# A change to a kernel

A Trainium2 kernel in raw Bass. Each change is traced through the code before it is run; then its result is given, and at the end why.

## The inputs

From the reference program:

~~~python
D_MODEL = 1024
BATCH = 1
SEQ = 256
DEPTH = 1
HEAD_DIM = 64
MOBA_HEADS = 8
MOBA_BLOCK = 256
MOBA_TOPK = 3
MOBA_Q_CHUNK = 16
SWA_Q_HEADS = 8
SWA_KV_HEADS = 2
SWA_WINDOW = 128
MEM_LEN = 256
XATTN_HEADS = 4
XATTN_HEAD_DIM = 128
N_GROUPS = 4
EXPERTS_PER_GROUP = 8
EXPERT_TOPK = 2
D_EXPERT = 256
RMS_EPS = 1e-6
NEG = -1e30
MOBA_WIDTH = MOBA_HEADS * HEAD_DIM
SWA_Q_WIDTH = SWA_Q_HEADS * HEAD_DIM
SWA_KV_WIDTH = SWA_KV_HEADS * HEAD_DIM
IN_SPLITS = (MOBA_WIDTH, MOBA_WIDTH, MOBA_WIDTH,
             SWA_Q_WIDTH, SWA_KV_WIDTH, SWA_KV_WIDTH,
             D_MODEL, D_MODEL)
IN_WIDTH = sum(IN_SPLITS)
kernel_name = "hybrid_moba_swa_gated_hiermoe"
_drawn_inputs = setup_inputs
def setup_inputs(seed: int = 0) -> dict:
    key = jax.random.key(seed)
    ks = jax.random.split(key, 24)
    L, D = DEPTH, D_MODEL
    f32 = jnp.float32
    nrm = lambda k, shape, fan_in: jax.random.normal(k, shape, f32) * (fan_in ** -0.5)
    gain = lambda k, shape: 1.0 + 0.02 * jax.random.normal(k, shape, f32)
    return {
        "x": jax.random.normal(ks[0], (BATCH, SEQ, D), f32),
        "mem": jax.random.normal(ks[1], (BATCH, MEM_LEN, D), f32),
        "mix_norm_g": gain(ks[2], (L, D)),
        "w_in": nrm(ks[3], (L, D, IN_WIDTH), D),
        "moba_out_w": nrm(ks[4], (L, MOBA_WIDTH, D), MOBA_WIDTH),
        "swa_out_w": nrm(ks[5], (L, SWA_Q_WIDTH, D), SWA_Q_WIDTH),
        "swa_sinks": 0.5 * jax.random.normal(ks[6], (L, SWA_Q_HEADS), f32),
        "mix_out_w": nrm(ks[7], (L, D, D), D),
        "xattn_norm_g": gain(ks[8], (L, D)),
        "mem_norm_g": gain(ks[9], (L, D)),
        "xattn_wq": nrm(ks[10], (L, D, XATTN_HEADS * XATTN_HEAD_DIM), D),
        "xattn_wkv": nrm(ks[11], (L, D, 2 * XATTN_HEADS * XATTN_HEAD_DIM), D),
        "xattn_wo": nrm(ks[12], (L, XATTN_HEADS * XATTN_HEAD_DIM, D), XATTN_HEADS * XATTN_HEAD_DIM),
        "ffn_norm_g": gain(ks[13], (L, D)),
        "router_group_w": nrm(ks[14], (L, D, N_GROUPS), D),
        "router_group_b": 0.01 * jax.random.normal(ks[15], (L, N_GROUPS), f32),
        "router_expert_w": nrm(ks[16], (L, D, N_GROUPS * EXPERTS_PER_GROUP), D),
        "router_expert_b": 0.01 * jax.random.normal(ks[17], (L, N_GROUPS * EXPERTS_PER_GROUP), f32),
        "expert_w_gate": nrm(ks[18], (L, N_GROUPS, EXPERTS_PER_GROUP, D, D_EXPERT), D),
        "expert_w_up": nrm(ks[19], (L, N_GROUPS, EXPERTS_PER_GROUP, D, D_EXPERT), D),
        "expert_w_down": nrm(ks[20], (L, N_GROUPS, EXPERTS_PER_GROUP, D_EXPERT, D), D_EXPERT),
        "final_norm_g": gain(ks[21], (D,)),
    }
def setup_inputs(seed=0):
    import zlib
    import numpy as np
    out = dict(_drawn_inputs(seed))
    spreads = {}
    factors = {'xattn_norm_g': 8.0,
     'mem_norm_g': 8.0,
     'router_group_b': 200.0,
     'router_expert_b': 42.488,
     'final_norm_g': 20.814,
     'ffn_norm_g': 8.0}
    for name, (base, spread) in spreads.items():
        noise = np.random.default_rng([zlib.crc32(name.encode()), seed]).standard_normal(out[name].shape)
        drawn = base * np.exp(spread * noise) if base else spread * noise
        out[name] = __import__('jax').numpy.asarray(drawn.astype(out[name].dtype))
    for name, factor in factors.items():
        out[name] = (out[name] * factor).astype(out[name].dtype)
    return out
~~~

## The kernel

This version passes the check below. Parts that the changes do not touch are left out, as marked.

~~~python
from contextlib import ExitStack
import concourse.bass as bass
from concourse import mybir
P = 128
def hybrid_layer(nc, x, mem, mix_norm_g, w_in, moba_out_w, swa_out_w, swa_sinks, mix_out_w, xattn_norm_g,
                 mem_norm_g, xattn_wq, xattn_wkv, xattn_wo, ffn_norm_g, router_group_w, router_group_b,
                 router_expert_w, router_expert_b, expert_w_gate, expert_w_up, expert_w_down,
                 final_norm_g, out):
    F32, F32R = mybir.dt.float32, mybir.dt.float32r
    I32, U32 = mybir.dt.int32, mybir.dt.uint32
    ALU, ACT, AX = mybir.AluOpType, mybir.ActivationFunctionType, mybir.AxisListType
    T, D = x.shape[1], x.shape[2]
    TT, KD = T // P, D // P
    HD, HEADS, WINDOW = 64, 8, 128
    PAIRS = HEADS // 2
    XH = 4
    XSCALE = float(P) ** -0.5
    NG, EPG = expert_w_gate.shape[1], expert_w_gate.shape[2]
    NE, FE = NG * EPG, expert_w_gate.shape[4]
    KF = FE // P
    WIN = 32
    QE = P // WIN
    QUADS = NE // QE
    ROUNDS = T // WIN
    EPS, NEG, BIG = 1e-6, -1e30, -3e38
    UNLISTED = 1000
    CW = 256
    HK = 4
    SK = T + WINDOW
# ... lines 30 to 36 left out
    def both_halves(w, col):
        return [w[:, h * HK:(h + 1) * HK, col:col + CW] for h in range(2)]
# ... lines 39 to 52 left out
    NC, NH = len(kinds), len(halves)
    at = {k: kinds.index(k) for k in kinds}
    last = {k: NC - 1 - kinds[::-1].index(k) for k in kinds}
    ON_DVE = {"merge": 1, "mix": 1, "xo": 2}
    def evac_count(c):
        if kinds[c] in ON_DVE:
            return sum(ON_DVE.get(k, 0) for k in kinds[:c + 1])
        return sum(k not in ON_DVE for k in kinds[:c + 1])
    NW, NS = 3, 3
    GU_CHUNKS, MOE_CHUNKS = KD, KD + KF * 2
    BODY_QUADS = 4
    BODIES, BODY_CHUNKS = QUADS // BODY_QUADS, BODY_QUADS * MOE_CHUNKS
    SLOTS = 22
    def slot_of_chunk(i):
        return i % SLOTS
    def loads_of_slot(s):
        return sum(slot_of_chunk(i) == s for i in range(BODY_CHUNKS))
    def landed(i, body):
        s = slot_of_chunk(i)
        nth = sum(slot_of_chunk(n) == s for n in range(i))
        return body * (32 * loads_of_slot(s)) + 32 * (nth + 1)
    def previous_user(i):
        users = [n for n in range(BODY_CHUNKS) if slot_of_chunk(n) == slot_of_chunk(i)]
        return users[users.index(i) - 1] if users.index(i) else users[-1] - BODY_CHUNKS
    RUN = 4
    KH = KD // RUN
# ... lines 79 to 82 left out
    with ctx:
        place = [(nc.sbuf_base + 63) // 64 * 64]
        def region(nbytes):
            place[0] += nbytes
            assert place[0] <= nc.sbuf_usable_end
            return place[0] - nbytes
        def sb(name, shape, dt, offset=None):
            n = 4
            for s in shape[1:]:
                n *= s
            offset = region((n + 31) // 32 * 32) if offset is None else offset
            return nc.alloc_sbuf_tensor_at(name, shape, dt, offset=offset)
        slot_at = [region(8192) for _ in range(11)]
        mem_raw = sb("mem_raw", [P, TT, D], F32, slot_at[8])
        mixT_hi = sb("mixT_hi", [P, 2 * PAIRS, T], F32R, slot_at[9])
        mixT_lo = sb("mixT_lo", [P, 2 * PAIRS, T], F32R, slot_at[10])
        w_at = region(NW * HK * CW * 4)
        w_raw = sb("w_raw", [P, NW, HK, CW], F32, w_at)
        w_hi = sb("w_hi", [P, NS, HK, CW], F32R)
        w_lo = sb("w_lo", [P, NS, HK, CW], F32R)
        xres = sb("xres", [P, TT, D], F32)
        xn_at = region(8192)
        xn = sb("xn", [P, TT, D], F32, xn_at)
        r1 = region(16384)
        hT_hi = sb("hT_hi", [P, KD, T], F32R, r1)
        hT_lo = sb("hT_lo", [P, KD, T], F32R, r1 + 8192)
        mgT_hi = sb("mgT_hi", [P, KD, T], F32R, r1)
        mgT_lo = sb("mgT_lo", [P, KD, T], F32R, r1 + 8192)
        h2T_hi = sb("h2T_hi", [P, KD, T], F32R, slot_at[9])
        h2T_lo = sb("h2T_lo", [P, KD, T], F32R, slot_at[10])
# ... lines 113 to 131 left out
        sc_at = region(6144 + 3072)
        scores = sb("scores", [P, 2, 2, SK], F32, sc_at)
        probT = sb("probT", [P, 2, SK], F32, sc_at + 6144)
        g_rows = sb("g_rows", [4 * KD, P], F32, sc_at)
        xprob = sb("xprob", [P, XH, TT, T], F32, sc_at)
        h3T = sb("h3T", [P, KD, T], F32, sc_at)
        ones_r = sb("ones_r", [P, P], F32R, sc_at + 8192)
        below_r = sb("below_r", [P, P], F32R, sc_at + 8192 + 512)
        slot_at += [xn_at, sc_at]
        slots = [sb(f"moe_slot{s}", [P, 2048], F32, a) for s, a in enumerate(slot_at)]
        assert len(slots) == SLOTS
        moe_x = sb("moe_x", [P, KD, P], F32, r1 + 8192)
        sel = sb("sel", [P, TT, QE, WIN], F32, r1 + 12288)
        sel_norm = sb("sel_norm", [P, TT, QE, WIN], F32, sc_at + 8192)
        selw = sb("selw", [P, TT, QE, WIN], F32, r1 + 13312)
        selwT = sb("selwT", [P, T], F32, r1 + 14336)
        silu_g = sb("silu_g", [P, FE], F32, r1 + 15360)
        hid = sb("hid", [P, FE], F32, r2 + 16384)
        hidT = sb("hidT", [P, KF, P], F32, r2 + 17408)
        fin_g = sb("fin_g", [P, D], F32, slot_at[10])
        rt = w_at
        def small(name, shape, dt=F32):
            nonlocal rt
            n = 4
            for s in shape[1:]:
                n *= s
            rt += (n + 31) // 32 * 32
            assert rt <= w_at + HK * CW * 4
            return nc.alloc_sbuf_tensor_at(name, shape, dt, offset=rt - (n + 31) // 32 * 32)
# ... lines 161 to 173 left out
        cmax, over, nover = small("cmax", [P, 1]), small("over", [P, 8]), small("nover", [P, 1])
        trips = small("trips", [P, 1], I32)
        ident = sb("ident", [P, P], F32)
# ... lines 177 to 190 left out
        mean_sq = sb("mean_sq", [P, 4 + 1, TT, 2], F32)
        mean_eps, rnorm = (sb(n, [P, 4 + 1, TT], F32) for n in ("mean_eps", "rnorm"))
# ... lines 193 to 199 left out
        PJ, SC, PT, PO = ([ctx.enter_context(nc.psum_tensor(f"{n}{i}", [P, 512], F32)) for i in range(2)]
                          for n in ("proj", "score", "probt", "attno"))
        LOGIT, LISTED, COUNTS = SC[0], SC[1], SC[0]
        ACC = ((PO[0], PJ[1]), (PO[1], PT[1]))
        HID_T, SEL_T = PT[0][:, 0:KF * P], SC[1][:, 0:T]
        NT_BANKS = (PT[0], PT[1], SC[0], SC[1])
        NT_BANKS3 = (SC[0], SC[1], PT[1], PO[1])
        def sem(name):
            return ctx.enter_context(nc.semaphore(name))
        x_in = [sem(f"x_in{t}") for t in range(TT)]
        mem_in, gain_in, small_in, wr_in, fin_in, gm_in = (
            sem(n) for n in ("mem_in", "gain_in", "small_in", "wr_in", "fin_in", "gm_in"))
# ... lines 212 to 218 left out
        sq_done, ms_done, rs_done, xn_done, x0n_done = (
            sem(n) for n in ("sq_done", "ms_done", "rs_done", "xn_done", "x0n_done"))
# ... lines 221 to 230 left out
        h3_act, h3_dve, r_ew, r_weight, r_posm, r_slots, w_step, logits_ps = (
            sem(n) for n in ("h3_act", "h3_dve", "r_ew", "r_weight", "r_posm", "r_slots", "w_step", "logits_ps"))
        r_step, r_top, r_exp, r_mask, pos_ps, trips_set = (
            sem(n) for n in ("r_step", "r_top", "r_exp", "r_mask", "pos_ps", "trips_set"))
        sel_made, gather_ps, moe_x_sb, selT_ps, selT_sb, chunk_used, silu_done, hid_done = (
            sem(n) for n in ("sel_made", "gather_ps", "moe_x_sb", "selT_ps", "selT_sb", "chunk_used",
                             "silu_done", "hid_done"))
        hidT_ps, hidT_sb, y_act, y_dve, y0_ps = (
            sem(n) for n in ("hidT_ps", "hidT_sb", "y_act", "y_dve", "y0_ps"))
        slots_moved = sem("slots_moved")
        back_ps = [[sem(f"back_ps{t}{half}") for half in range(2)] for t in range(TT)]
        fin_xg, fin_act, fin_dve, out_done = (sem(n) for n in ("fin_xg", "fin_act", "fin_dve", "out_done"))
        block = ctx.enter_context(nc.Block())
        MEM_NORM, X2_NORM, X3_NORM = 1, 2, 3
        V1 = last["vx"]
        def sq_count(n, t):
            return 2 * n + t + 1 if n in (0, MEM_NORM) else 4 + 4 * (n - X2_NORM) + 3 + t
        STEPS = HEADS + 3
        FIRST_UNDER = 6
        XS_BANKS = (SC[0], SC[1], PO[0], PO[1])
        UNITS = 2 * PAIRS
        def s_max_count(j):
            return 2 * min(j + 1, PAIRS) + 4 * max(j + 1 - PAIRS, 0)
        def s_exp_count(j):
            return 4 * min(j + 1, PAIRS) + 5 * max(j + 1 - PAIRS, 0)
        @block.sync
        def _(sp):
            for t in range(TT):
                sp.dma_start(xres[:, t], x[0, t * P:(t + 1) * P, :]).then_inc(x_in[t], 16)
            for i, g in enumerate((mix_norm_g, mem_norm_g, xattn_norm_g, ffn_norm_g)):
                sp.dma_start(g_rows[i * KD:(i + 1) * KD, :], g[0].rearrange("(k p) -> k p", p=P)).then_inc(gain_in, 16)
            def load_half(g):
                if g >= NW:
                    sp.wait_ge(lo_done, g - NW + 1)
                sp.dma_start(w_raw[:, g % NW], halves[g]).then_inc(w_in_sem[g % NW], 16)
            def load_experts(i, body):
                q, c = divmod(i, MOE_CHUNKS)
                s, e0 = slot_of_chunk(i), (body * BODY_QUADS + q) * QE
                if c < GU_CHUNKS:
                    kh, e = divmod(c, QE)
                    dst = slots[s][:].rearrange("p (j n) -> p j n", j=2)
                    sp.dma_start(dst[:, 0:1], wg_v[kh, :, bass.ds(e0 + e, 1), :]).then_inc(moe_in[s], 16)
                    sp.dma_start(dst[:, 1:2], wu_v[kh, :, bass.ds(e0 + e, 1), :]).then_inc(moe_in[s], 16)
                else:
                    kt, pair = divmod(c - GU_CHUNKS, 2)
                    dst = slots[s][:].rearrange("p (e d) -> p e d", e=2)
                    for i in range(2):
                        sp.dma_start(dst[:, i:i + 1], wd_v[kt, :, bass.ds(e0 + 2 * pair + i, 1), :])\
                            .then_inc(moe_in[s], 16)
            for g in range(NW):
                load_half(g)
            sp.dma_start(gains_moe[:], ffn_norm_g[0].rearrange("(h p r) -> p h r", p=P, r=RUN)).then_inc(gm_in, 16)
            sp.dma_start(mem_raw[:], mem[0].rearrange("(t p) d -> p t d", p=P)).then_inc(mem_in, 16)
            sp.dma_start(wr[:, :, 0:NG], router_group_w[0].rearrange("(k p) n -> p k n", p=P)).then_inc(wr_in, 16)
# ... lines 285 to 309 left out
            load_experts(15, 0)
            sp.wait_ge(half_done, NH - 1)
            load_experts(16, 0)
            sp.wait_ge(half_done, NH)
            for i in range(17, 20):
                load_experts(i, 0)
            sp.wait_ge(sq_done, sq_count(X3_NORM, TT - 1))
            load_experts(20, 0)
            sp.wait_ge(logits_ps, 1)
            load_experts(21, 0)
            for i in range(SLOTS, BODY_CHUNKS):
                sp.wait_ge(chunk_used, previous_user(i) + 1)
                load_experts(i, 0)
            sp.wait_ge(trips_set, 1)
            total = sp.value_load(trips[0:1, 0:1], min_val=BODIES, max_val=BODIES * ROUNDS)
# ... lines 325 to 329 left out
            sp.dma_start(fin_g[:], final_norm_g.rearrange("(a n) -> a n", a=1).broadcast_to([P, D]))\
                .then_inc(fin_in, 16)
            for t in range(TT):
                for half, scaled in ((1, fin_dve), (0, fin_act)):
                    cols = slice(half * 512, (half + 1) * 512)
                    sp.wait_ge(scaled, t + 1)
                    sp.dma_start(out[0, t * P:(t + 1) * P, cols], xres[:, t, cols]).then_inc(out_done, 16)
            sp.wait_ge(out_done, 16 * 2 * TT)
        @block.gpsimd
        def _(pool):
            pool.memset(ident[:], 0.0).then_inc(c_misc, 1)
            pool.memset(mean_sq[:], 0.0)
            pool.memset(ones[:], 1.0).then_inc(c_ones, 1)
# ... lines 343 to 346 left out
            for kind in range(2):
                pool.iota(dist[:, kind, 0:P], [[1, P]], base=0, channel_multiplier=-1,
                          allow_small_or_imprecise_dtypes=True).then_inc(c_misc, 1)
                pool.iota(dist[:, kind, P:SK], [[1, T]], base=-P, channel_multiplier=-1,
                          allow_small_or_imprecise_dtypes=True).then_inc(c_misc, 1)
            pool.wait_ge(c_misc, 6)
            for kind in range(2):
# ... lines 354 to 360 left out
            pool.iota(iota_e[:], [[1, NE]], base=0, channel_multiplier=0,
                      allow_small_or_imprecise_dtypes=True).then_inc(c_misc, 1)
            pool.iota(iota_rw[:], [[WIN, ROUNDS]], base=UNLISTED, channel_multiplier=0,
                      allow_small_or_imprecise_dtypes=True).then_inc(c_misc, 1)
            pool.wait_ge(c_ones, 1)
            pool.affine_select(out=below[:], in_=ones[:], compare_op=ALU.is_gt, fill=0.0, base=0,
                               pattern=[[1, P]], channel_multiplier=-1).then_inc(c_misc, 1)
            def inverse_root(n):
                for t in range(TT):
                    pool.wait_ge(ms_done, 2 * n + t + 1)
                    pool.tensor_tensor(rnorm[:, n, t:t + 1], mean_eps[:, n, t:t + 1], mhalf[:, 0:1], ALU.pow)\
                        .then_inc(rs_done, 1)
# ... lines 373 to 396 left out
            def then(op):
                nonlocal written
                op.then_inc(w_step, 1)
                written += 1
                pool.wait_ge(w_step, written)
# ... lines 402 to 411 left out
        def _(act):
# ... lines 413 to 417 left out
            act.dma_start(br[:, NG:NG + NE], router_expert_b).then_inc(small_in, 16)
            def squares(n, src, t, half, junk=xn):
                cols = slice(half * 512, (half + 1) * 512)
                act.activation(junk[:, t, cols], src, ACT.Square, scale=float(D) ** -0.5,
                               accum_out=mean_sq[:, n, t, half:half + 1]).then_inc(sq_done, 1)
            def whole_squares(n, rows, t):
                act.activation(xn[:, t], rows[:, t], ACT.Square, scale=float(D) ** -0.5,
                               accum_out=mean_sq[:, n, t, 0:1]).then_inc(sq_done, 1)
            def row_squares(n, rows, t, half):
                squares(n, rows[:, t, half * 512:(half + 1) * 512], t, half)
            def unit_hi(n, hi, u):
                act.wait_ge(nt_ps, 4 * n + u + 1)
                for i in range(2):
                    k = 2 * u + i
                    op = act.activation(hi[:, k], NT_BANKS[u][:, i * T:(i + 1) * T], ACT.Copy,
                                        scale=gains[:, n, k:k + 1])
                op.then_inc(nt_hi, 1)
            def split_hi(g):
                if g >= NH:
                    return
                act.wait_ge(w_in_sem[g % NW], 16 * (g // NW + 1))
                if g >= NS:
                    act.wait_ge(half_done, g - NS + 1)
                act.activation(w_hi[:, g % NS], w_raw[:, g % NW], ACT.Copy).then_inc(hi_done, 1)
            def evacuate(c):
                k, i, src = kinds[c], kinds[:c].count(kinds[c]), PJ[c % 2]
# ... lines 444 to 469 left out
            def exponentials(j):
                b = j % 2
                act.wait_ge(s_max, s_max_count(j))
                for tt in range(TT):
                    cols = slice(0, P) if tt == 0 else slice(P, SK)
                    for hh in range(2):
                        i = 2 * tt + hh
                        act.activation(scores[:, b, hh, cols], scores[:, b, hh, cols], ACT.Exp,
                                       bias=nmax[:, b, tt, hh:hh + 1], accum_out=rsum[:, b, i:i + 1]).then_inc(s_exp, 1)
                if j >= PAIRS:
                    act.activation(sink_exp[:, b], sink_arg[:, b], ACT.Exp).then_inc(s_exp, 1)
            def prob_out(j):
                act.wait_ge(pt_ps, j + 1)
                if j:
                    act.wait_ge(pv_ps, j)
                for hh in range(2):
                    act.activation(probT[:, hh], PT[hh][:, 0:SK], ACT.Copy).then_inc(pt_sb, 1)
            def mix_out_hi(j):
                act.wait_ge(pv_ps, j + 1)
                act.activation(mixT_hi[:, j], PO[j % 2][:, 0:T], ACT.Copy).then_inc(mix_hi, 1)
            for t in range(TT):
                act.wait_ge(x_in[t], 16)
                whole_squares(0, xres, t)
            act.wait_ge(rs_done, 1)
            act.activation(xn[:, 0], xres[:, 0], ACT.Copy, scale=rnorm[:, 0, 0:1]).then_inc(x0n_done, 1)
            split_hi(0)
            act.wait_ge(c_gain, 1)
# ... lines 497 to 520 left out
            def sigmoids(m):
                for g in (0, KD):
                    act.activation(gates[:, g + 2 * m:g + 2 * m + 2], gates[:, g + 2 * m:g + 2 * m + 2],
                                   ACT.Sigmoid).then_inc(sig_done, 1)
# ... lines 525 to 529 left out
            def merged_hi(m):
                act.wait_ge(mg_sum, m + 1)
                act.activation(mgT_hi[:, 2 * m:2 * m + 2], gates[:, 2 * m:2 * m + 2], ACT.Copy).then_inc(mg_hi, 1)
            for m in range(4):
                c = at["merge"] + m
# ... lines 535 to 540 left out
            def step(c):
                split_hi(2 * c + 2)
                split_hi(2 * c + 3)
                if kinds[c] not in ON_DVE:
                    evacuate(c)
# ... lines 546 to 564 left out
            def xexponentials(h):
                act.wait_ge(xs_max, 2 * h + 2)
                for tt in range(TT):
                    act.activation(xprob[:, h, tt], XS_BANKS[h][:, tt * T:(tt + 1) * T], ACT.Exp,
                                   scale=xscale[:, tt:tt + 1], bias=xnmax[:, h, tt:tt + 1],
                                   accum_out=xsum[:, h, tt:tt + 1]).then_inc(xs_exp, 1)
            xexponentials(0)
            split_hi(2 * V1 + 2)
# ... lines 573 to 577 left out
            def ox_out_hi(h):
                act.wait_ge(xpv_ps, h + 1)
                act.activation(oxT_hi[:, h], PO[h % 2][:, 0:T], ACT.Copy).then_inc(ox_hi, 1)
            for h in range(XH):
                if h % 2 == 0:
                    act.wait_ge(xpt_ps, h + 1)
                    if h:
                        act.wait_ge(xpv_ps, h - 1)
                    act.activation(xpT[:, 0], PT[0][:], ACT.Copy).then_inc(xpt_act, 1)
                if h:
                    ox_out_hi(h - 1)
# ... lines 589 to 591 left out
            def h3_out(u):
                act.wait_ge(nt_ps, 4 * X3_NORM + u + 1)
                act.activation(h3T[:, 2 * u:2 * u + 2], NT_BANKS3[u][:].rearrange("p (k q) -> p k q", k=2),
                               ACT.Copy).then_inc(h3_act, 1)
            h3_out(0)
            act.wait_ge(ev_dve, evac_count(NC - 1) - 2)
            for t in range(TT):
                row_squares(X3_NORM, xres, t, 0)
            h3_out(2)
            act.wait_ge(ev_dve, evac_count(NC - 1))
            for t in range(TT):
                row_squares(X3_NORM, xres, t, 1)
            for t in range(TT):
                act.wait_ge(r_top, t + 1)
                act.activation(g_exp[:, t], g_log[:, t, 0:NG], ACT.Exp, bias=g_neg[:, t:t + 1],
                               accum_out=g_sum[:, t:t + 1]).then_inc(r_exp, 1)
            for t in range(TT):
                act.wait_ge(r_top, TT + t + 1)
                act.activation(e2[:, t:t + 1], e_top[:, t, 1:2], ACT.Exp, bias=e_neg[:, t:t + 1]).then_inc(r_exp, 1)
            act.wait_ge(trips_set, 1)
            total = act.value_load(trips[0:1, 0:1], min_val=BODIES, max_val=BODIES * ROUNDS)
            with act.Fori(0, total) as body:
                for q in range(BODY_QUADS):
# ... lines 615 to 619 left out
                        .then_inc(hidT_sb, 1)
                    act.wait_ge(y0_ps, n + 1)
                    act.activation(y_sb[:, 0:512], SC[0][:], ACT.Copy).then_inc(y_act, 1)
            for half in range(2):
                for t in range(TT):
                    act.wait_ge(back_ps[t][half], total * BODY_QUADS)
                    squares(4, ACC[t][half][:], t, half, xres)
            for t in range(TT):
                act.wait_ge(fin_xg, t + 1)
                act.wait_ge(rs_done, 2 * 4 + t + 1)
                act.activation(xres[:, t, 0:512], moe_x[:, 4 * t:4 * t + 4].rearrange("p k s -> p (k s)"), ACT.Copy,
                               scale=rnorm[:, 4, t:t + 1]).then_inc(fin_act, 1)
        @block.vector
        def _(dve):
            def means(n, t):
                dve.wait_ge(sq_done, sq_count(n, t))
                dve.tensor_scalar(mean_eps[:, n, t:t + 1], mean_sq[:, n, t, 0:1], mean_sq[:, n, t, 1:2], EPS,
                                  ALU.add, ALU.add).then_inc(ms_done, 1)
            def normalise(n, src, tiles=range(TT)):
                for t in range(TT):
                    means(n, t)
                for t in tiles:
                    dve.wait_ge(rs_done, 2 * n + t + 1)
                    dve.tensor_scalar(xn[:, t], src[:, t], rnorm[:, n, t:t + 1], None, ALU.mult).then_inc(xn_done, 1)
            def unit_lo(n, hi, lo, u):
                dve.wait_ge(nt_hi, 4 * n + u + 1)
                for i in range(2):
                    k = 2 * u + i
                    op = dve.scalar_tensor_tensor(out=lo[:, k], in0=NT_BANKS[u][:, i * T:(i + 1) * T],
                                                  scalar=gains[:, n, k:k + 1], in1=hi[:, k].bitcast(F32),
                                                  op0=ALU.mult, op1=ALU.subtract)
                op.then_inc(nt_lo, 1)
            def split_lo(g):
                if g >= NH:
                    return
                dve.wait_ge(hi_done, g + 1)
                dve.tensor_tensor(w_lo[:, g % NS], w_raw[:, g % NW], w_hi[:, g % NS].bitcast(F32), ALU.subtract)\
                    .then_inc(lo_done, 1)
            def bias_and_max(j):
# ... lines 659 to 662 left out
                for hh in range(2):
                    h = 2 * (j % PAIRS) + hh
                    dve.scalar_tensor_tensor(out=scores[:, b, hh], in0=dist[:, int(swa)], scalar=2.0 ** -(h + 1),
                                             in1=SC[hh][:, 0:SK], op0=ALU.mult, op1=ALU.add).then_inc(s_bias, 1)
                dve.wait_ge(s_bias, 2 * j + 2)
                for tt in range(TT):
                    cols = slice(0, P) if tt == 0 else slice(P, SK)
                    dve.tensor_reduce(nmax[:, b, tt], scores[:, b, :, cols], axis=AX.X, op=ALU.max,
                                      negate=True).then_inc(s_max, 1)
                if swa:
                    h = 2 * (j % PAIRS)
# ... lines 674 to 682 left out
            def inverse_sums(j):
                b = j % 2
                dve.wait_ge(s_exp, s_exp_count(j))
                if j >= PAIRS:
                    dve.tensor_tensor(rsum[:, b], rsum[:, b], sink_exp[:, b], ALU.add).then_inc(c_sink, 1)
                    sunk[0] += 1
                    dve.wait_ge(c_sink, 1 + sunk[0])
                dve.reciprocal(rinv[:, b], rsum[:, b]).then_inc(s_inv, 1)
            def mix_out_lo(j):
                dve.wait_ge(mix_hi, j + 1)
                dve.tensor_tensor(mixT_lo[:, j], PO[j % 2][:, 0:T], mixT_hi[:, j].bitcast(F32), ALU.subtract)\
                    .then_inc(mix_lo, 1)
# ... lines 695 to 728 left out
            def merged_lo(m):
                dve.wait_ge(mg_hi, m + 1)
                dve.tensor_tensor(mgT_lo[:, 2 * m:2 * m + 2], gates[:, 2 * m:2 * m + 2],
                                  mgT_hi[:, 2 * m:2 * m + 2].bitcast(F32), ALU.subtract).then_inc(mg_lo, 1)
            for m in range(4):
# ... lines 734 to 748 left out
                dve.tensor_tensor(ga, ga, gb, ALU.add).then_inc(mg_sum, 1)
            def add_residual(src, col):
                dst = xres[:, :, col:col + CW]
                dve.tensor_tensor(dst, dst, src[:].rearrange("p (t n) -> p t n", t=TT), ALU.add).then_inc(ev_dve, 1)
            def step(c):
                split_lo(2 * c + 2)
                split_lo(2 * c + 3)
# ... lines 756 to 774 left out
            def x_maxima(h):
                dve.wait_ge(xs_ps, h + 1)
                dve.tensor_reduce(xmax[:, h], XS_BANKS[h][:].rearrange("p (t m) -> p t m", t=TT), axis=AX.X,
                                  op=ALU.max).then_inc(xs_max, 1)
                dve.wait_ge(xs_max, 2 * h + 1)
                dve.scalar_tensor_tensor(out=xnmax[:, h], in0=xmax[:, h], scalar=-1.0, in1=xscale[:], op0=ALU.mult,
                                         op1=ALU.mult).then_inc(xs_max, 1)
            def x_inverse_sums(h):
                dve.wait_ge(xs_exp, 2 * h + 2)
                dve.reciprocal(xinv[:, h], xsum[:, h]).then_inc(xs_inv, 1)
# ... lines 785 to 794 left out
            def ox_out_lo(h):
                dve.wait_ge(ox_hi, h + 1)
                dve.tensor_tensor(oxT_lo[:, h], PO[h % 2][:, 0:T], oxT_hi[:, h].bitcast(F32), ALU.subtract)\
                    .then_inc(ox_lo, 1)
# ... lines 799 to 810 left out
            def h3_out(u):
                dve.wait_ge(nt_ps, 4 * X3_NORM + u + 1)
                dve.tensor_copy(h3T[:, 2 * u:2 * u + 2], NT_BANKS3[u][:].rearrange("p (k q) -> p k q", k=2))\
                    .then_inc(h3_dve, 1)
# ... lines 815 to 824 left out
            def mark(ts, op):
                op.then_inc(r_step, 1)
                steps[0] += 1
                for t in ts:
                    done[t] = steps[0]
            def after(ts):
                dve.wait_ge(r_step, max(done[t] for t in ts))
            both_tiles = range(TT)
            mark(both_tiles, dve.memset(g_log[:], BIG))
            after(both_tiles)
            dve.wait_ge(rs_done, 2 * (X3_NORM + 1))
            dve.wait_ge(logits_ps, 1)
            for t in range(TT):
                mark([t], dve.scalar_tensor_tensor(out=g_log[:, t, 0:NG], in0=LOGIT[:, t * 64:t * 64 + NG],
# ... lines 839 to 891 left out
            dve.wait_ge(r_posm, 1)
            dve.tensor_scalar(slot_of[:], posm[:], -float(UNLISTED), None, ALU.add).then_inc(r_slots, 1)
            after(both_tiles)
            mark(both_tiles, dve.tensor_scalar(over[:, 0:ROUNDS - 1], iota_rw[:, 1:ROUNDS], cmax[:], float(UNLISTED),
# ... lines 896 to 898 left out
            after(both_tiles)
            dve.tensor_scalar(trips[:], nover[:], float(BODIES), float(BODIES), ALU.mult, ALU.add).then_inc(trips_set, 1)
            dve.wait_ge(r_slots, 1)
            rnorm_bc = rnorm[:, X3_NORM].unsqueeze(2).unsqueeze(3).broadcast_to([P, TT, QE, WIN])
            iota_s = iota_e[:, 0:WIN].unsqueeze(1).unsqueeze(1).broadcast_to([P, TT, QE, WIN])
            dve.wait_ge(c_gain, 3)
            def one_hots(experts, made):
                dve.tensor_tensor(sel[:], slot_of[:, :, experts].unsqueeze(3).broadcast_to([P, TT, QE, WIN]),
                                  iota_s, ALU.is_equal).then_inc(sel_made, 1)
                dve.wait_ge(sel_made, made + 1)
                dve.tensor_tensor(sel_norm[:], sel[:], rnorm_bc, ALU.mult).then_inc(sel_made, 1)
# ... lines 910 to 913 left out
            with dve.Fori(0, total) as body:
                for q in range(BODY_QUADS):
# ... lines 916 to 935 left out
                    dve.wait_ge(chunk_used, n * MOE_CHUNKS + MOE_CHUNKS)
                    dve.tensor_copy(y_sb[:, 512:], SC[1][:]).then_inc(y_dve, 1)
            dve.wait_ge(fin_in, 16)
            for t in range(TT):
                dve.wait_ge(sq_done, sq_count(X3_NORM, TT - 1) + t + 1)
                dve.tensor_tensor(moe_x[:, 4 * t:4 * t + 4].rearrange("p k s -> p (k s)"), ACC[t][0][:],
                                  fin_g[:, 0:512], ALU.mult).then_inc(fin_xg, 1)
            for t in range(TT):
                means(4, t)
            for t in range(TT):
                dve.wait_ge(rs_done, 2 * 4 + t + 1)
                dve.scalar_tensor_tensor(out=xres[:, t, 512:], in0=ACC[t][1][:], scalar=rnorm[:, 4, t:t + 1],
                                         in1=fin_g[:, 512:], op0=ALU.mult, op1=ALU.mult).then_inc(fin_dve, 1)
        @block.tensor
        def _(pe):
            def transpose_unit(banks, src, u, t):
                for i in range(2):
                    k = 2 * u + i
                    op = pe.transpose(banks[u][:, i * T + t * P:i * T + (t + 1) * P], src[:, t, k * P:(k + 1) * P],
                                      ident[:])
                return op
            def transpose_normalised(ready):
                for units in ((0, 1), (2, 3)):
                    for t in range(TT):
                        pe.wait_ge(*ready[t])
                        for u in units:
                            op = transpose_unit(NT_BANKS, xn, u, t)
                            if t == TT - 1:
                                op.then_inc(nt_ps, 1)
            def transpose_residual(banks, u, added_count):
                pe.wait_ge(ev_dve, added_count)
                for t in range(TT):
                    op = transpose_unit(banks, xres, u, t)
                op.then_inc(nt_ps, 1)
            def product(ps, a, b, start, stop):
                pe.matmul(ps, a[0], b[0], start=start, stop=False, skip_group_check=True)
                pe.matmul(ps, a[0], b[1], start=False, stop=False, skip_group_check=True)
                return pe.matmul(ps, a[1], b[0], start=False, stop=stop, skip_group_check=True)
            def half_chunk(g, hi, lo, ready=None, before=0, tiles=1):
# ... lines 975 to 978 left out
                if h == 0 and c >= 2:
                    pe.wait_ge(ev_dve if kinds[c - 2] in ON_DVE else ev_act, evac_count(c - 2))
                if g == 2 * at["merge"] + 1:
                    pe.wait_ge(nt_lo, 4 * MEM_NORM + 2)
# ... lines 983 to 985 left out
                for k in range(HK):
                    if ready is not None and k % tiles == 0:
                        pe.wait_ge(ready, before + (k0 + k) // tiles + 1)
                    for j in range(2):
                        W = (w_hi[:, b, k], w_lo[:, b, k])
                        wcol = [w[:, j * P:(j + 1) * P] for w in W]
                        X = (hi[:, k0 + k], lo[:, k0 + k])
# ... lines 993 to 1003 left out
            def pair_scores(j):
                swa, i = divmod(j, PAIRS)
                pe.wait_ge(ev_act, evac_count(at["kvb"] if swa else at["ka"] + i // 2))
                if j:
                    pe.wait_ge(s_bias, 2 * j)
# ... lines 1009 to 1018 left out
            def pair_transposes(j):
                pe.wait_ge(s_norm, 4 * (j + 1))
                if j:
                    pe.wait_ge(pt_sb, 2 * j)
                for hh in range(2):
                    for i in range(3):
                        cols = slice(i * P, (i + 1) * P)
                        op = pe.transpose(PT[hh][:, cols], scores[:, j % 2, hh, cols], ident[:])
                op.then_inc(pt_ps, 1)
            def pair_values(j):
                swa, i = divmod(j, PAIRS)
                pe.wait_ge(ev_act, evac_count(at["kvb"] if swa else at["va"] + i // 2))
                pe.wait_ge(pt_sb, 2 * j + 2)
                if j >= 2:
# ... lines 1033 to 1041 left out
            pe.wait_ge(gain_in, 64)
            pe.transpose(PO[0][:, 0:4 * KD], g_rows[:], ident[0:4 * KD, 0:4 * KD]).then_inc(c_gain_ps, 1)
            transpose_normalised(((x0n_done, 1), (xn_done, 1)))
            pe.wait_ge(c_ones, 1)
# ... lines 1046 to 1067 left out
            def chunk(c, hi, lo, *ready):
                half_chunk(2 * c, hi, lo, *ready)
                half_chunk(2 * c + 1, hi, lo, *ready)
# ... lines 1071 to 1083 left out
            def x_scores(h):
                pe.wait_ge(ev_act, evac_count((at["qx"], last["qx"])[h // 2]))
                for tt in range(TT):
                    op = pe.matmul(XS_BANKS[h][:, tt * T:(tt + 1) * T], qx[:, h, tt * P:(tt + 1) * P], kx[:, h],
                                   start=True, stop=True)
                op.then_inc(xs_ps, 1)
# ... lines 1090 to 1095 left out
            def x_transposes(h):
                pe.wait_ge(xs_norm, 2 * h + 2)
                for mt in range(2):
                    for tt in range(TT):
                        op = pe.transpose(PT[h % 2][:, mt * T + tt * P:mt * T + (tt + 1) * P],
                                          xprob[:, h, tt, mt * P:(mt + 1) * P], ident[:])
                op.then_inc(xpt_ps, 1)
            def x_values(h):
                pe.wait_ge((xpt_act, xpt_dve)[h % 2], h // 2 + 1)
                if h >= 2:
                    pe.wait_ge(ox_lo, h - 1)
                for mt in range(2):
                    op = pe.matmul(PO[h % 2][:, 0:T], vx[:, mt, h * P:(h + 1) * P], xpT[:, h % 2, mt * T:(mt + 1) * T],
                                   start=mt == 0, stop=mt == 1)
                op.then_inc(xpv_ps, 1)
# ... lines 1111 to 1117 left out
            X = 2 * at["xo"]
# ... lines 1119 to 1125 left out
            def logits(ks):
                for k in ks:
                    for t in range(TT):
                        op = pe.matmul(LOGIT[:, t * 64:t * 64 + NG + NE], h3T[:, k, t * P:(t + 1) * P], wrg[:, k],
                                       start=k == 0 and t == 0, stop=k == KD - 1, skip_group_check=True)
                return op
# ... lines 1132 to 1136 left out
            pe.wait_ge(h3_act, 2)
            logits((4, 5))
            pe.wait_ge(h3_dve, 2)
            logits((6, 7)).then_inc(logits_ps, 1)
            def copy_residual(half):
                for t in range(TT):
                    pe.matmul(ACC[t][half][:], ident[:], xres[:, t, half * 512:(half + 1) * 512], start=True,
                              stop=True)
            copy_residual(0)
            pe.wait_ge(c_misc, 17)
            pe.wait_ge(r_mask, 2)
            flat = both[:].rearrange("p t e -> p (t e)")
            pe.matmul(LISTED[:, 0:2 * NE], below_r[:], flat, start=True, stop=False, skip_group_check=True)
            pe.matmul(LISTED[:, NE:2 * NE], ones_r[:], both[:, 0], start=False, stop=True, skip_group_check=True)\
                .then_inc(pos_ps, 1)
            pe.matmul(COUNTS[:, 0:NE], ones_r[:], both[:, 0], start=True, stop=False)
            pe.matmul(COUNTS[:, 0:NE], ones_r[:], both[:, 1], start=False, stop=True).then_inc(pos_ps, 1)
            copy_residual(1)
            pe.wait_ge(trips_set, 1)
            total = pe.value_load(trips[0:1, 0:1], min_val=BODIES, max_val=BODIES * ROUNDS)
            with pe.Fori(0, total) as body:
                for q in range(BODY_QUADS):
                    n = body * BODY_QUADS + q
                    pe.wait_ge(sel_made, n * 3 + 2)
                    runs = xres[:].rearrange("p t (h q r) -> p t h r q", h=KH, r=RUN)
                    for k in range(KD):
                        for t in range(TT):
                            op = pe.matmul(SC[k // 4][:, (k % 4) * P:(k % 4 + 1) * P], runs[:, t, k // RUN, k % RUN],
                                           sel_norm[:, t].rearrange("p e s -> p (e s)"), start=t == 0, stop=t == TT - 1)
                        if k % 4 == 3:
                            op.then_inc(gather_ps, 1)
                    for k in range(KD):
                        kh, r = divmod(k, RUN)
                        if r == 0:
# ... lines 1171 to 1191 left out
                    def down_loaded(kt):
                        for pair in range(2):
                            i = q * MOE_CHUNKS + GU_CHUNKS + 2 * kt + pair
                            pe.wait_ge(moe_in[slot_of_chunk(i)], landed(i, body))
                    def down(half, kt):
                        for e in range(QE):
                            s = slot_of_chunk(q * MOE_CHUNKS + GU_CHUNKS + 2 * kt + e // 2)
                            col = (e % 2) * D + half * 512
                            op = pe.matmul(SC[half][e * WIN:(e + 1) * WIN, :], hidT[:, kt, e * WIN:(e + 1) * WIN],
                                           slots[s][:, col:col + 512], start=kt == 0, stop=kt == KF - 1)
                            if half == 1 and e % 2 == 1:
                                op.then_inc(chunk_used, 1)
                        return op
                    def back_to_tokens(t, half):
                        pe.matmul(ACC[t][half][:], selwT[:, t * P:(t + 1) * P],
                                  y_sb[:, half * 512:(half + 1) * 512], start=False, stop=True,
                                  skip_group_check=True).then_inc(back_ps[t][half], 1)
                    pe.wait_ge(hidT_sb, n + 1)
                    down_loaded(0)
# ... lines 1211 to 1222 left out
_INS = ["x", "mem", "mix_norm_g", "w_in", "moba_out_w", "swa_out_w", "swa_sinks", "mix_out_w", "xattn_norm_g",
        "mem_norm_g", "xattn_wq", "xattn_wkv", "xattn_wo", "ffn_norm_g", "router_group_w", "router_group_b",
        "router_expert_w", "router_expert_b", "expert_w_gate", "expert_w_up", "expert_w_down", "final_norm_g"]
_OUTS = [((1, 256, 1024), "float32")]
def kernel(**inputs):
# ... lines 1228 to 1233 left out
    for name in _INS:
        a = _np.ascontiguousarray(inputs[name])
        arrays[f"in_{name}_dram"] = a
        args.append(nc.dram_tensor(f"in_{name}_dram", a.shape, _mybir.dt.from_np(a.dtype), kind="ExternalInput").ap())
    for i, (shape, dtype) in enumerate(_OUTS):
        dt = _mybir.dt.from_np(_np.dtype(dtype))
        args.append(nc.dram_tensor(f"out_{i}_dram", shape, dt, kind="ExternalOutput").ap())
# ... lines 1241 to 1245 left out
~~~

## The check

Each version is built for the chip and then run in the instruction-level simulator with its race detector on. The run must end, and the outputs must be finite and agree with the reference within bounds. A version can fail by a data race, a semaphore race, a deadlock, NaN or inf, wrong values, a read of memory that it has not written, or a refusal by the build. The simulator fills memory that was never written with NaN and refuses most reads of bytes that still belong to an earlier tile.

## Change 1, to the kernel above

~~~diff
--- before.py
+++ after.py
@@ -64,7 +64,7 @@
     BODIES, BODY_CHUNKS = QUADS // BODY_QUADS, BODY_QUADS * MOE_CHUNKS
     SLOTS = 22
     def slot_of_chunk(i):
-        return i % SLOTS
+        return i % SLOTS if i < 2 * SLOTS else i - 2 * SLOTS + 9
     def loads_of_slot(s):
         return sum(slot_of_chunk(i) == s for i in range(BODY_CHUNKS))
     def landed(i, body):
@@ -100,9 +100,11 @@
         w_raw = sb("w_raw", [P, NW, HK, CW], F32, w_at)
         w_hi = sb("w_hi", [P, NS, HK, CW], F32R)
         w_lo = sb("w_lo", [P, NS, HK, CW], F32R)
-        xres = sb("xres", [P, TT, D], F32)
+        xres_at = region(8192)
+        xres = sb("xres", [P, TT, D], F32, xres_at)
         xn_at = region(8192)
         xn = sb("xn", [P, TT, D], F32, xn_at)
+        xg = sb("xg", [P, TT, D], F32, xn_at)
         r1 = region(16384)
         hT_hi = sb("hT_hi", [P, KD, T], F32R, r1)
         hT_lo = sb("hT_lo", [P, KD, T], F32R, r1 + 8192)
@@ -137,18 +139,19 @@
         h3T = sb("h3T", [P, KD, T], F32, sc_at)
         ones_r = sb("ones_r", [P, P], F32R, sc_at + 8192)
         below_r = sb("below_r", [P, P], F32R, sc_at + 8192 + 512)
-        slot_at += [xn_at, sc_at]
+        slot_at += [sc_at, xres_at]
         slots = [sb(f"moe_slot{s}", [P, 2048], F32, a) for s, a in enumerate(slot_at)]
         assert len(slots) == SLOTS
         moe_x = sb("moe_x", [P, KD, P], F32, r1 + 8192)
         sel = sb("sel", [P, TT, QE, WIN], F32, r1 + 12288)
         sel_norm = sb("sel_norm", [P, TT, QE, WIN], F32, sc_at + 8192)
         selw = sb("selw", [P, TT, QE, WIN], F32, r1 + 13312)
+        junk3 = [sb(f"junk3{half}", [P, TT, 512], F32, r1 + (8192, 12288)[1 - half]) for half in range(2)]
         selwT = sb("selwT", [P, T], F32, r1 + 14336)
         silu_g = sb("silu_g", [P, FE], F32, r1 + 15360)
         hid = sb("hid", [P, FE], F32, r2 + 16384)
         hidT = sb("hidT", [P, KF, P], F32, r2 + 17408)
-        fin_g = sb("fin_g", [P, D], F32, slot_at[10])
+        fin_g = sb("fin_g", [P, D], F32, slot_at[8])
         rt = w_at
         def small(name, shape, dt=F32):
             nonlocal rt
@@ -238,6 +241,7 @@
         hidT_ps, hidT_sb, y_act, y_dve, y0_ps = (
             sem(n) for n in ("hidT_ps", "hidT_sb", "y_act", "y_dve", "y0_ps"))
         slots_moved = sem("slots_moved")
+        xg_done, res_copied = sem("xg_done"), sem("res_copied")
         back_ps = [[sem(f"back_ps{t}{half}") for half in range(2)] for t in range(TT)]
         fin_xg, fin_act, fin_dve, out_done = (sem(n) for n in ("fin_xg", "fin_act", "fin_dve", "out_done"))
         block = ctx.enter_context(nc.Block())
@@ -313,9 +317,10 @@
             sp.wait_ge(half_done, NH)
             for i in range(17, 20):
                 load_experts(i, 0)
-            sp.wait_ge(sq_done, sq_count(X3_NORM, TT - 1))
+            sp.wait_ge(logits_ps, 1)
             load_experts(20, 0)
-            sp.wait_ge(logits_ps, 1)
+            sp.wait_ge(xg_done, 2 * TT)
+            sp.wait_ge(res_copied, 1)
             load_experts(21, 0)
             for i in range(SLOTS, BODY_CHUNKS):
                 sp.wait_ge(chunk_used, previous_user(i) + 1)
@@ -333,7 +338,7 @@
                 for half, scaled in ((1, fin_dve), (0, fin_act)):
                     cols = slice(half * 512, (half + 1) * 512)
                     sp.wait_ge(scaled, t + 1)
-                    sp.dma_start(out[0, t * P:(t + 1) * P, cols], xres[:, t, cols]).then_inc(out_done, 16)
+                    sp.dma_start(out[0, t * P:(t + 1) * P, cols], xg[:, t, cols]).then_inc(out_done, 16)
             sp.wait_ge(out_done, 16 * 2 * TT)
         @block.gpsimd
         def _(pool):
@@ -424,7 +429,12 @@
                 act.activation(xn[:, t], rows[:, t], ACT.Square, scale=float(D) ** -0.5,
                                accum_out=mean_sq[:, n, t, 0:1]).then_inc(sq_done, 1)
             def row_squares(n, rows, t, half):
-                squares(n, rows[:, t, half * 512:(half + 1) * 512], t, half)
+                src = rows[:, t, half * 512:(half + 1) * 512]
+                if n == X3_NORM:
+                    act.activation(junk3[half][:, t], src, ACT.Square, scale=float(D) ** -0.5,
+                                   accum_out=mean_sq[:, n, t, half:half + 1]).then_inc(sq_done, 1)
+                else:
+                    squares(n, src, t, half)
             def unit_hi(n, hi, u):
                 act.wait_ge(nt_ps, 4 * n + u + 1)
                 for i in range(2):
@@ -601,6 +611,18 @@
             act.wait_ge(ev_dve, evac_count(NC - 1))
             for t in range(TT):
                 row_squares(X3_NORM, xres, t, 1)
+            act.wait_ge(sq_done, sq_count(X3_NORM, TT - 1))
+            for t in range(TT):
+                for h in range(2):
+                    half = slice(h * (D // 2), (h + 1) * (D // 2))
+                    if KH == 2:
+                        src = xres[:, t, half].rearrange("p (q r) -> p r q", r=RUN)
+                        dst = xg[:, t, half].rearrange("p (r q) -> p r q", r=RUN)
+                    else:
+                        runs = slice(h * (RUN // 2), (h + 1) * (RUN // 2))
+                        src = xres[:, t].rearrange("p (q r) -> p r q", r=RUN)[:, runs]
+                        dst = xg[:, t].rearrange("p (r q) -> p r q", r=RUN)[:, runs]
+                    act.activation(dst, src, ACT.Copy).then_inc(xg_done, 1)
             for t in range(TT):
                 act.wait_ge(r_top, t + 1)
                 act.activation(g_exp[:, t], g_log[:, t, 0:NG], ACT.Exp, bias=g_neg[:, t:t + 1],
@@ -623,11 +645,11 @@
             for half in range(2):
                 for t in range(TT):
                     act.wait_ge(back_ps[t][half], total * BODY_QUADS)
-                    squares(4, ACC[t][half][:], t, half, xres)
+                    squares(4, ACC[t][half][:], t, half, xg)
             for t in range(TT):
                 act.wait_ge(fin_xg, t + 1)
                 act.wait_ge(rs_done, 2 * 4 + t + 1)
-                act.activation(xres[:, t, 0:512], moe_x[:, 4 * t:4 * t + 4].rearrange("p k s -> p (k s)"), ACT.Copy,
+                act.activation(xg[:, t, 0:512], moe_x[:, 4 * t:4 * t + 4].rearrange("p k s -> p (k s)"), ACT.Copy,
                                scale=rnorm[:, 4, t:t + 1]).then_inc(fin_act, 1)
         @block.vector
         def _(dve):
@@ -944,7 +966,7 @@
                 means(4, t)
             for t in range(TT):
                 dve.wait_ge(rs_done, 2 * 4 + t + 1)
-                dve.scalar_tensor_tensor(out=xres[:, t, 512:], in0=ACC[t][1][:], scalar=rnorm[:, 4, t:t + 1],
+                dve.scalar_tensor_tensor(out=xg[:, t, 512:], in0=ACC[t][1][:], scalar=rnorm[:, 4, t:t + 1],
                                          in1=fin_g[:, 512:], op0=ALU.mult, op1=ALU.mult).then_inc(fin_dve, 1)
         @block.tensor
         def _(pe):
@@ -1140,9 +1162,11 @@
             logits((6, 7)).then_inc(logits_ps, 1)
             def copy_residual(half):
                 for t in range(TT):
-                    pe.matmul(ACC[t][half][:], ident[:], xres[:, t, half * 512:(half + 1) * 512], start=True,
-                              stop=True)
+                    op = pe.matmul(ACC[t][half][:], ident[:], xres[:, t, half * 512:(half + 1) * 512], start=True,
+                                   stop=True)
+                return op
             copy_residual(0)
+            copy_residual(1).then_inc(res_copied, 1)
             pe.wait_ge(c_misc, 17)
             pe.wait_ge(r_mask, 2)
             flat = both[:].rearrange("p t e -> p (t e)")
@@ -1151,17 +1175,16 @@
                 .then_inc(pos_ps, 1)
             pe.matmul(COUNTS[:, 0:NE], ones_r[:], both[:, 0], start=True, stop=False)
             pe.matmul(COUNTS[:, 0:NE], ones_r[:], both[:, 1], start=False, stop=True).then_inc(pos_ps, 1)
-            copy_residual(1)
+            pe.wait_ge(xg_done, 2 * TT)
             pe.wait_ge(trips_set, 1)
             total = pe.value_load(trips[0:1, 0:1], min_val=BODIES, max_val=BODIES * ROUNDS)
             with pe.Fori(0, total) as body:
                 for q in range(BODY_QUADS):
                     n = body * BODY_QUADS + q
                     pe.wait_ge(sel_made, n * 3 + 2)
-                    runs = xres[:].rearrange("p t (h q r) -> p t h r q", h=KH, r=RUN)
                     for k in range(KD):
                         for t in range(TT):
-                            op = pe.matmul(SC[k // 4][:, (k % 4) * P:(k % 4 + 1) * P], runs[:, t, k // RUN, k % RUN],
+                            op = pe.matmul(SC[k // 4][:, (k % 4) * P:(k % 4 + 1) * P], xg[:, t, k * P:(k + 1) * P],
                                            sel_norm[:, t].rearrange("p e s -> p (e s)"), start=t == 0, stop=t == TT - 1)
                         if k % 4 == 3:
                             op.then_inc(gather_ps, 1)
~~~

### Trace

1. The hunks, in order.
 - `slot_of_chunk`: chunks 44 and up go to `i - 44 + 9`.
 - `xres` gets a named offset `xres_at`; `xg` aliases `xn_at`.
 - `slot_at += [sc_at, xres_at]`: slot 20 is now `sc_at`, slot 21 is `xres_at`. `junk3` is two 4096-byte buffers at `r1 + 12288` (half 0) and `r1 + 8192` (half 1). `fin_g` goes from `slot_at[10]` to `slot_at[8]`.
 - New semaphores `xg_done` and `res_copied`.
 - SP: waits before loads 20 and 21 change, and output DMAs read `xg`.
 - Act: X3 squares write `junk3`; four permuting copies fill `xg`; the final squares and scaling write `xg`.
 - DVE: the final scaling writes `xg`.
 - PE: `copy_residual(1)` moves up and signals `res_copied`; there is a wait on `xg_done`; the gather reads `xg`.

2. Chunk numbering. KD = 8, KF = 2, MOE_CHUNKS = 12, BODY_CHUNKS = 48. Chunks 44, 45, 46, 47 were in slots 0 to 3 and are now in 9 to 12. `loads_of_slot` gives 2 for slot 0 and 3 for slot 9. `landed(9, 0)` = 32, `landed(31, 0)` = 64, `landed(44, 0)` = 96, and `landed(9, 1)` = 96 + 32 = 128. Slots 0 to 3 now count 64 a body. Loader and reader both derive from one function, so the numbers agree.

3. Can the new mapping deadlock or overwrite? `previous_user(44)` = 31, so SP waits `chunk_used` >= 32; 45 waits 33 and 47 waits 35. PE reaches 32 uses with chunks 0 to 31, all issued earlier. Load 43 waits 22. For the next body `previous_user(9)` = -4 (chunk 44), `previous_user(12)` = -1, `previous_user(0)` = -26 and `previous_user(13)` = -13. Each predecessor is already issued when its successor waits. In the printed `down`, `chunk_used` rises by kt, then pair, the chunk order. The gate/up increments are in omitted lines. No cycle appears, and each slot has at most one pending load, so its `moe_in` wait cannot be met by a later chunk's DMA.

4. `fin_g`. Its 4096 bytes fit in slot 8, whose last user per body is chunk 30. The old slot 10 ended with chunk 32 and would now end with 45. The wait before the load is in omitted lines 325 to 329. A count adequate for chunk 32 covers chunk 30, and one written through `previous_user(10)` gets stricter. `mem_raw` in that slot is long overwritten by load 8.

5. Space. `xres` still takes one 8192-byte region (2 * 1024 * 4). `xg` and `junk3` are aliases. The list still has 22 entries, as the assert requires. Two semaphores are added against the 256 on the core, of which some are reserved; the full total is partly hidden but nothing printed is near it.

6. Load 20 goes to `sc_at` for 8192 bytes, holding `h3T`. `sp.wait_ge(logits_ps, 1)` precedes it, and logits is the last reader of `h3T`. The removed `sq_done` wait protected `xn_at` as a slot, a role it no longer has. `ones_r`, `below_r` and `sel_norm` start at `sc_at + 8192` or above, outside.

7. Load 21 overwrites `xres`. Who still reads it? The X3 transposes and both residual copies are on PE, and `res_copied` sits on the last copy. The Trainium skill's TensorE page says matmuls complete in program order, so the earlier reads are finished too. Act reads in the squares and in the four copies; before the copies comes `act.wait_ge(sq_done, sq_count(X3_NORM, TT - 1))`, and SP waits `xg_done` >= 4. DVE's additions ended before `ev_dve` reached the value Act waited for. After that the printed loop reads `xg` only, and the final writes and DMAs name `xg`. All old readers are covered.

8. The square count: norms 0 and 1 give 4, X2 four more, X3 four more, making 12. `sq_count(3, 1)` = 4 + 4 + 3 + 1 = 12. This orders Act's X2 junk writes to `xn` before the `xg` writes to the same bytes. The older PE reads of `xn` are the transposes for norms 0 and 1, on which the projections and everything up to `ev_dve` depend.

9. Is the permutation right? KH = 8 // 4 = 2, so the first branch runs. It writes xg[512h + 128r + q] = xres[512h + 4q + r]. The old gather read `runs[:, t, k // 4, k % 4]`, element q = xres[512h + 4q + r]. With k = 4h + r the new slice starts at 128k = 512h + 128r. For k = 0, h and r are 0; for k = 5, h = 1, r = 1, start 640; for k = 7, start 896. All equal. The source is [P, 4, 128] with element steps 1 and 4, fp32 in SBUF, legal for ScalarE.

10. `pe.wait_ge(xg_done, 2 * TT)` needs 4, and Act makes 2 * 2 = 4. Act's copies wait only on its own squares, before `r_top`, so no cycle with PE or DVE arises. Both gather tiles are written before the first read.

11. Moving `copy_residual(1)`. It writes `ACC[0][1]` = PJ[1] and `ACC[1][1]` = PT[1]. PT[1] was `NT_BANKS3[2]`, read by Act's `h3_out(2)`; `pe.wait_ge(h3_act, 2)` precedes. PJ[1] was a projection bank. PE's `h3_dve` >= 2 wait needs DVE's units 1 and 3, and unit 3's transpose follows an `ev_dve` wait in omitted lines. Columns 768 to 1023 of the residual come from the last addition, so that evacuation is in. LISTED and COUNTS are SC[1] and SC[0], so the moved matmuls share no bank with routing. `start=True` over 512 columns sets the accumulator as before.

12. `junk3`. Half 0 covers `r1 + 12288` to 16384, half 1 `r1 + 8192` to 12288. Later tenants are `sel`, `selw`, `selwT`, `silu_g` and `moe_x`. DVE's first `sel` write follows `dve.wait_ge(rs_done, 2 * (X3_NORM + 1))`, which needs the X3 means and so `sq_done` = 12. `moe_x` is filled after the gather, which needs `sel_made`.

13. Earlier tenants of those bytes: `hT_lo` and `mgT_lo`, finished once the mix additions are counted. Half 0 writes begin after `evac_count(NC - 1) - 2`, while PE may still run the last `xo` chunk on `oxT_hi` and `oxT_lo`. Are those tensors in the upper half of r1? Their offsets are in omitted lines 113 to 131. If `oxT` lay at `r1 + 12288` this would be a race. Half 1 waits for the full `evac_count(NC - 1)`, and the reversed index `1 - half` places the early half in the upper piece, consistent with something live only in the lower one. The printed lines show no conflict; the point stays open.

14. The end. Act waits `back_ps[t][half]` at `total * 4` before writing junk into `xg`. That last matmul follows the final gather on PE, so the gather reads are complete. Squares reach 16; `sq_count(4, 0)` = 15 is half 1 of tile 0 in the order printed. The final Act write and the DVE write both wait `rs_done` 9 or 10, behind those squares, and touch disjoint columns. The output DMA waits `fin_dve` or `fin_act` for the same columns of `xg`. No write is left unordered.

15. Weighing. Slot arithmetic, permutation, bank reuse and the lifetimes of `xres` and `xg` all close. The riskiest new access with a printed closure is load 21 over `xres`, closed by `xg_done` >= 4 together with `res_copied`. The remaining doubt is a possible race of `junk3[0]` with a hidden tenant of r1 during the last `xo` chunk. The forecast is that the version passes.

Verdict before the run: it passes the check (chance of passing: 77 in 100).

### Result

The version passed the check. It also gave the right result on a Trainium2 chip.

## Why change 1 passed

A near version failed with a data race:

~~~text
RaceCondition: Single-core race (core 0)
WRITE(fin_g_118) without proper synchronization with prior op WRITE(moe_slot10_96) that updates moe_loaded10 to 176, but this WRITE only waited on moe_loaded10 >= 160. Both are SDMA packets (numbered per (queue, engine) ring, over the whole run, in the order their producers registered them): prior is packets on HWDGE queue of SP (qSPDynamicHW) engines 0,1,2,3,4,5,6,7,8,9,10,11,12,13,14,15 (#262 on engine 0); current is packets on HWDGE queue of SP (qSPDynamicHW) engines 0,1,2,3,4,5,6,7,8,9,10,11,12,13,14,15 (#268 on engine 0): same ring (engine 0), but no packet from #262 up to (not including) [cut]
[cut]
~~~

From that version to this one:

~~~diff
--- before.py
+++ after.py
@@ -152,5 +152,5 @@
         hid = sb("hid", [P, FE], F32, r2 + 16384)
         hidT = sb("hidT", [P, KF, P], F32, r2 + 17408)
-        fin_g = sb("fin_g", [P, D], F32, slot_at[10])
+        fin_g = sb("fin_g", [P, D], F32, slot_at[8])
         rt = w_at
         def small(name, shape, dt=F32):
~~~

The fragile spot is the slot that the final gain reuses. With `i - 2 * SLOTS + 9`, chunks 44 to 47 go to slots 9 to 12, so slot 10 holds chunks 10, 32 and 45. `fin_g = sb("fin_g", [P, D], F32, slot_at[8])` puts the gain in slot 8, which holds only chunks 8 and 30.

The near version kept `slot_at[10]`. Each load adds 32 to the slot's semaphore, 96 a body in slot 10. Over two bodies chunk 32 ends at 96 + 64 = 160, and chunk 45's first DMA brings 176. That is the message: the `fin_g` write was ordered only behind 160, while a `moe_slot10` write reached 176. The wait before the `fin_g` load is left out. The kernel before the change passed with `fin_g` in slot 10, so that wait covers chunk 32; the message shows that it does not cover chunk 45. The 160 alone does not show the first point, because load 45's own wait on `chunk_used` also reaches back to chunk 32. A wait that covers chunk 32 also covers chunk 30, since PE uses the chunks in order.

Both writes sit on SP's queue. The DMA page of the Trainium skill says that DMAs on one queue are not ordered among themselves, only by the completion semaphore; for these two writes the message agrees. Before the change slot 10 ended with chunk 32, so the old offset was safe.

The reuse of `xres` as slot 21 is held by `sp.wait_ge(xg_done, 2 * TT)` and `sp.wait_ge(res_copied, 1)`.

The trace in hindsight. The forecast was right. Step 4 decided it: it found that slot 10 "would now end with 45" and that a wait adequate for chunk 32 covers chunk 30. It rested on the left-out wait; its alternative of a stricter wait is not what the near run showed, since that run waited only to 160. Step 15 ranked load 21 over `xres` as the riskiest access and did not name `fin_g`. Step 13 stayed open on the left-out offsets of `oxT_hi` and `oxT_lo` and partly guessed from `1 - half`; the pass settles that the simulator saw no race there. The swapped order of the two halves was not run.

To carry over. When chunks are remapped onto slots, recompute the last chunk of each slot that a later tensor reuses, and check that the wait before that tensor's load covers this chunk, even when both DMAs share one queue.
